# A change to a kernel

A Trainium2 kernel in Tile. Each change is traced through the code before it is run; then its result is given, and at the end why.

## The inputs

From the reference program:

~~~python
D_MODEL = 2048
BATCH = 1
SEQ = 256
DEPTH = 1
RWKV_HEAD_DIM = 64
RWKV_HEADS = (D_MODEL // 2) // RWKV_HEAD_DIM
RWKV_DIM = RWKV_HEADS * RWKV_HEAD_DIM
DECAY_LORA = 64
ICLR_LORA = 64
GATE_LORA = 160
ATTN_HEAD_DIM = 64
ATTN_Q_HEADS = (D_MODEL // 2) // ATTN_HEAD_DIM
ATTN_KV_HEADS = max(1, ATTN_Q_HEADS // 8)
ATTN_GROUP = ATTN_Q_HEADS // ATTN_KV_HEADS
WINDOW = 128
FFN_DIM = 4 * D_MODEL
NORM_EPS = 1e-6
RWKV_GN_EPS = 64e-5
N_BRANCHES = 2
RWKV_COLS = 3 * RWKV_DIM + DECAY_LORA + ICLR_LORA + GATE_LORA
ATTN_Q_COLS = ATTN_Q_HEADS * ATTN_HEAD_DIM
ATTN_KV_COLS = ATTN_KV_HEADS * ATTN_HEAD_DIM
ATTN_COLS = ATTN_Q_COLS + 2 * ATTN_KV_COLS
GATE_COLS = N_BRANCHES * D_MODEL
IN_COLS = RWKV_COLS + ATTN_COLS + GATE_COLS
kernel_name = "hybrid_rwkv7_swa_sink_alibi_block"
_first_inputs = setup_inputs
~~~

The reference program's inputs, by name, type and shape:

~~~text
x: float32 [1, 256, 2048]
c: float32 [1, 2048]
w_ada: float32 [1, 2048, 12288]
b_ada: float32 [1, 12288]
norm1_gain: float32 [1, 2048]
w_in: float32 [1, 2048, 8736]
b_in: float32 [1, 8736]
rwkv_mix: float32 [1, 3360]
rwkv_w0: float32 [1, 1024]
rwkv_w2: float32 [1, 64, 1024]
rwkv_a0: float32 [1, 1024]
rwkv_a2: float32 [1, 64, 1024]
rwkv_g2: float32 [1, 160, 1024]
rwkv_k_k: float32 [1, 1024]
rwkv_k_a: float32 [1, 1024]
rwkv_r_k: float32 [1, 16, 64]
rwkv_ln_w: float32 [1, 1024]
rwkv_ln_b: float32 [1, 1024]
attn_sinks: float32 [1, 16]
w_branch_rwkv: float32 [1, 1024, 2048]
w_branch_attn: float32 [1, 1024, 2048]
w_out: float32 [1, 2048, 2048]
norm2_gain: float32 [1, 2048]
w_up: float32 [1, 2048, 8192]
w_down: float32 [1, 8192, 2048]
final_gain: float32 [2048]
~~~

## The kernel

This version passes the check below. Parts that the changes do not touch are left out, as marked.

~~~python
import math
from contextlib import ExitStack
import numpy as np
import concourse.bass as bass
import concourse.tile as tile
from concourse import mybir
from concourse._compat import with_exitstack
F32 = mybir.dt.float32
F32R = mybir.dt.float32r
AF = mybir.ActivationFunctionType
ALU = mybir.AluOpType
AX = mybir.AxisListType
PSUM = bass.MemoryType.PSUM
P = 128
T = 256
D = 2048
KC = D // P
C = 1024
FFN = 4 * D
HQ = 16
WIN = 128
L = 64
RAWB = 3
# ... lines 24 to 29 stand in the diff
GN_EPS = 64e-5
KAPPA = -math.exp(-0.5)
O_R, O_K, O_V, O_WD, O_GD = 0, 1024, 2048, 3072, 3200
O_Q, O_AK, O_GR, O_GA = 3360, 4384, 4640, 6688
K_ID, K_BO, K_MT, K_B2, K_LV, K_DI, K_RS, K_ON, K_I16 = 0, 128, 256, 384, 386, 450, 834, 1094, 1222
K_N = 1478
def _constants():
    k = np.zeros((P, K_N), np.float32)
# ... lines 38 to 56 left out
    rs = np.ones((NCH, L + 1), np.float32)
# ... lines 58 to 62 left out
def hybrid_block(ctx: ExitStack, tc, x, c, w_ada, b_ada, norm1_gain, w_in, b_in, rwkv_mix, rwkv_w0,
# ... lines 64 to 67 left out
    V, S, G, TE = nc.vector, nc.scalar, nc.gpsimd, nc.tensor
    const = ctx.enter_context(tc.tile_pool(name="const", bufs=1))
    wp = ctx.enter_context(tc.tile_pool(name="wp", bufs=2))
    hp = ctx.enter_context(tc.tile_pool(name="hp", bufs=1))
    mm = ctx.enter_context(tc.tile_pool(name="mm", bufs=4, space=PSUM))
    ax = ctx.enter_context(tc.tile_pool(name="ax", bufs=4, space=PSUM))
    uid = [0]
    def nm(s):
        uid[0] += 1
        return f"{s}_{uid[0]}"
    def ps_mm():
        return mm.tile([P, 512], F32, tag="mm", name=nm("mm"))
    def ps_ax():
        return ax.tile([P, 512], F32, tag="ax", name=nm("ax"))
    kt = const.tile([P, K_N], F32, name="kt")
    nc.sync.dma_start(kt[:], consts)
    ident = kt[:, K_ID:K_ID + P]
    bones = kt[:, K_BO:K_BO + P]
    ones = kt[:, K_ON:K_ON + P]
    colA = const.tile([P, P], F32, name="colA")
    colB = const.tile([P, 72], F32, name="colB")
# ... lines 89 to 92 left out
    sc1 = const.tile([P, KC], F32, name="sc1")
    sh1 = const.tile([P, KC], F32, name="sh1")
    sc2 = const.tile([P, KC], F32, name="sc2")
    sh2 = const.tile([P, KC], F32, name="sh2")
    gtc = const.tile([P, 2 * KC], F32, name="gtc")
    kam = const.tile([P, 8], F32, name="kam")
    sinkb = const.tile([P, HQ], F32, name="sinkb")
    A_BR, A_BL, A_BQ, A_BK, A_BG, A_MX, A_ML, A_G1, A_C = 0, 24, 27, 35, 37, 69, 93, 96, 112
    B_W0, B_A0, B_KK, B_KA, B_RK, B_LW, B_LB, B_G2 = 0, 8, 16, 24, 32, 40, 48, 56
    mx_ctx = ExitStack()
# ... lines 103 to 111 stand in the diff
        nc.sync.dma_start(dst[r0:r0 + n, :], src.rearrange("(a b) -> a b", b=P))
    rows(rowA, A_C, c, 16)
    rows(rowA, A_G1, norm1_gain, 16)
    xt = [tl(n, (D,)) for n in ("yh", "yl")]
    for tb in range(2):
        nc.sync.dma_start(xt[tb][:], x[tb * P:(tb + 1) * P, :])
    rows(rowC, 0, b_ada, 96)
    rows(rowA, A_BR, b_in[0:3328], 26)
    nc.sync.dma_start(rowA[26:27, 0:32], b_in[3328:3360].rearrange("(a b) -> a b", a=1))
    rows(rowA, A_BQ, b_in[O_Q:O_Q + 42 * P], 42)
    rows(rowA, A_MX, rwkv_mix[0:3328], 26)
    nc.sync.dma_start(rowA[95:96, 0:32], rwkv_mix[3328:3360].rearrange("(a b) -> a b", a=1))
    for r0, src, n in ((B_W0, rwkv_w0, 8), (B_A0, rwkv_a0, 8), (B_KK, rwkv_k_k, 8),
                       (B_KA, rwkv_k_a, 8), (B_RK, rwkv_r_k, 8), (B_LW, rwkv_ln_w, 8),
                       (B_LB, rwkv_ln_b, 8), (B_G2, norm2_gain, 16)):
# ... lines 127 to 137 left out
    def ada_sum(acc, n, dst, c0, seg, gain):
        ps = ps_ax()
# ... lines 140 to 143 left out
        if gain is not None:
            V.scalar_tensor_tensor(o, in0=o, scalar=1.0, in1=gain[:, c0:c0 + n], op0=ALU.add, op1=ALU.mult)
    def ada_tile(seg, part, q):
        t = wp.tile([P, 4, 512], F32, tag="raw", bufs=RAWB, name=nm("ada"))
        nc.sync.dma_start(t[:], w_ada[q * 512:(q + 1) * 512, seg * D + part * 512:seg * D + (part + 1) * 512]
                          .rearrange("(a p) n -> p a n", p=P))
        return t
    def ada_pe(seg, part, dst, gain):
        pg = ps_ax()
        for q in range(4):
            t = ada_tile(seg, part, q)
            for a in range(4):
# ... lines 156 to 166 stand in the diff
                ck = cpad[:, 4 * q + a, 0:1]
                if q == 0 and a == 0:
                    V.tensor_scalar(acc[:], t[:, a, :], ck, None, op0=ALU.mult)
                else:
                    V.scalar_tensor_tensor(acc[:], in0=t[:, a, :], scalar=ck, in1=acc[:],
                                           op0=ALU.mult, op1=ALU.add)
            yield
        ada_sum(acc, 4, dst, 4 * part, seg, gain)
    def ada_vec(seg, dst, gain=None):
        for part in range(4):
            yield from ada_dve(seg, part, dst, gain)
# ... lines 178 to 180 left out
    def rows_of(dst, wide, cols):
        V.tensor_copy(wide[:], cols.unsqueeze(2).broadcast_to([P, KC, P]))
        for j in range(4):
            ps = ps_ax()
            for i in range(4):
                TE.matmul(ps[:, i * P:(i + 1) * P], lhsT=wide[:, 4 * j + i, :], rhs=ident, start=True, stop=True)
            S.copy(dst[:, j * 512:(j + 1) * 512], ps[:])
# ... lines 188 to 209 stand in the diff
            m = min(step, n - a)
            hi = wp.tile([P, m, width], F32R, tag="whi", bufs=4, name=nm("whi"))
            lo = wp.tile([P, m, width], F32R, tag="wlo", bufs=4, name=nm("wlo"))
            S.copy(hi[:], raw[:, a:a + m, :])
            V.tensor_tensor(lo[:], raw[:, a:a + m, :], hi[:].bitcast(F32), op=ALU.subtract)
            yield a, m, hi, lo
    def feed(w, k0, nk, c0, blocks, xh, xl, begin, end):
        width = sum(m for _, _, m in blocks)
        raw = wp.tile([P, nk, width], F32, tag="raw", bufs=RAWB, name=nm("raw"))
        nc.sync.dma_start(raw[:], w.rearrange("(kc p) n -> p kc n", p=P)[:, k0:k0 + nk, c0:c0 + width])
        for a, n, hi, lo in split(raw, nk, width):
            for kk in range(n):
                k = k0 + a + kk
                o = 0
                for ps, j, m in blocks:
                    for i, (wt, xx) in enumerate(((hi, xh), (hi, xl), (lo, xh))):
                        TE.matmul(ps[0:m, j * T:(j + 1) * T], lhsT=wt[:, kk, o:o + m], rhs=xx[:, k, :],
                                  start=(k == begin and i == 0 and j == 0), stop=(k == end and i == 2),
                                  skip_group_check=True)
                    o += m
        pulse()
    def cols_product(w, kblocks, c0, widths, xh, xl):
        ps = ps_mm()
        for k0 in range(0, kblocks, 8):
            feed(w, k0, 8, c0, [(ps, j, m) for j, m in enumerate(widths)], xh, xl, 0, kblocks - 1)
        return ps
    def rows_product(w, kb0, kblocks, c0, uh, ul):
        pss = [ps_mm(), ps_ax()]
        wv = w.rearrange("(kc p) n -> p kc n", p=P)
        for k0 in range(0, kblocks, 4):
            raw = wp.tile([P, 4, 512], F32, tag="raw", bufs=RAWB, name=nm("raw"))
            nc.sync.dma_start(raw[:], wv[:, kb0 + k0:kb0 + k0 + 4, c0:c0 + 512])
            for a, n, hi, lo in split(raw, 4, 512):
                for kk in range(n):
                    k = k0 + a + kk
                    for tb in range(2):
                        sl = slice(tb * P, (tb + 1) * P)
                        for i, (uu, wt) in enumerate(((uh, hi), (uh, lo), (ul, hi))):
                            TE.matmul(pss[tb][:], lhsT=uu[:, k, sl], rhs=wt[:, kk, :],
                                      start=(k == 0 and i == 0), stop=(k == kblocks - 1 and i == 2))
# ... lines 250 to 256 stand in the diff
        S.activation(dst, dst, AF.Sqrt)
        V.reciprocal(dst, dst)
    for tb in range(2):
        S.activation(sq[:], xt[tb][:], AF.Square, accum_out=st_s[:, tb:tb + 1])
    rstd_of(st_s[:, 2:4], st_s[:, 0:2], D, NORM_EPS)
    S.activation(xt[0][:], xt[0][:], AF.Copy, scale=st_s[:, 2:3])
    V.tensor_scalar(xt[1][:], xt[1][:], st_s[:, 3:4], None, op0=ALU.mult)
    for k2 in range(KC // 2):
        ps = ps_ax()
        for i in range(2):
            for tb in range(2):
# ... lines 268 to 272 left out
    ma = tl("ma", (KC, T))
    def flat(t, g=0):
        return t[:, 2 * g:2 * g + 2, :].rearrange("p a b -> p (a b)")
    def modulated(part):
        gemv = ada_pe if part == 0 else ada_dve
        yield from gemv(1, part, sc1, colA[:, A_G1:A_G1 + KC])
        yield from gemv(0, part, sh1, None)
        for k in range(4 * part, 4 * part + 4):
            t = xnT[k // 2][:, k % 2, :]
            V.tensor_scalar(t, t, sc1[:, k:k + 1], sh1[:, k:k + 1], op0=ALU.mult, op1=ALU.add)
            S.copy(hA[:, k, :], t)
            V.tensor_tensor(hB[:, k, :], t, hA[:, k, :].bitcast(F32), op=ALU.subtract)
    e_l, e_k = ps_mm(), ps_mm()
    e_q = [ps_mm(), ps_ax(), ps_ax(), ps_ax()]
    drain(modulated(0))
    for part in range(4):
        k0 = 4 * part
        if part < 3:
            bg.append(modulated(part + 1))
            rate["bg"] = RATE_ADA
        feed(w_in, k0, 4, O_WD, [(e_l, 0, P), (e_l, 1, P)], hA, hB, 0, KC - 1)
        feed(w_in, k0, 4, O_AK, [(e_k, 0, P), (e_k, 1, P)], hA, hB, 0, KC - 1)
        for q in range(2):
            feed(w_in, k0, 4, O_Q + 512 * q, [(e_q[2 * q + a], j, P) for a in range(2) for j in range(2)],
                 hA, hB, 0, KC - 1)
        for g in range(0, NGA, 2):
            ps = [ps_mm(), ps_ax()]
            feed(w_in, k0, 4, O_GA + 256 * g, [(ps[a], j, P) for a in range(2) for j in range(2)],
                 hA, hB, k0, k0 + 3)
            for a in range(2):
                o = flat(ma, g + a)
                if part == 0:
                    S.copy(o, ps[a][:])
# ... lines 306 to 319 left out
    tw = mx.tile([P, T], F32, name="tw")
    sgd = mx.tile([P, T], F32, name="sgd")
    sgd2 = mx.tile([32, T], F32, name="sgd2")
    ps = e_l
    shifted(tw, ps[:, 0:T], P, 24)
    S.activation(tw[0:L, :], tw[0:L, :], AF.Tanh)
    shifted(sgd, ps[:, T:2 * T], P, 25)
    S.activation(sgd[:], sgd[:], AF.Sigmoid)
    sgx = tl("sgx", (NCH, L + 1))
    G.memset(sgx[:, :, 0:1], 0.0)
    sbd = [[tl(f"sbd{i}{j}", (P,)) for j in range(2)] for i in range(2)]
    for i in range(2):
        for j in range(2):
            G.memset(sbd[i][j][:], 0.0)
    HS = [slice(0, L), slice(L, 2 * L)]
    def c4(t):
# ... lines 336 to 572 stand in the diff
            ps = cols_product(w_in, KC, off + ss * 256, [P, P], hA, hB)
            for i in range(2):
                b = 2 * ss + i
# ... lines 576 to 582 stand in the diff
        m = tl("m", (20,), 4)
        for hh in range(2):
            hs = slice(hh * L, (hh + 1) * L)
            ps = ps_ax()
            TE.matmul(ps[:, 0:P], lhsT=qT[hs, 0:P], rhs=kd[hs, kv, 0:P], start=True, stop=True)
            TE.matmul(ps[:, P:W3], lhsT=qT[hs, P:T], rhs=kd[hs, kv, :], start=True, stop=True)
            V.scalar_tensor_tensor(sT[:, hh, :], in0=kt[:, K_DI:K_DI + W3],
                                   scalar=-(2.0 ** (-(2 * qb + hh + 1) / 2.0)), in1=ps[:, 0:W3],
                                   op0=ALU.mult, op1=ALU.add)
        yield
        V.tensor_reduce(m[:, 0:2], sT[:, :, 0:P], axis=AX.X, op=ALU.max)
# ... lines 594 to 597 left out
        V.tensor_tensor(m2(0), m2(0), sk, op=ALU.max)
        V.tensor_scalar(m[:, 4:8], m[:, 0:4], -1.0, None, op0=ALU.mult)
        V.tensor_tensor(m2(2), sk, m2(0), op=ALU.subtract)
        S.activation(m[:, 8:12], m[:, 8:12], AF.Exp)
        for n in range(2):
            for hh in range(2):
                o = sT[:, hh, 0:P] if n == 0 else sT[:, hh, P:W3]
                i = 2 * n + hh
                S.activation(o, o, AF.Exp, bias=m[:, 4 + i:5 + i], scale=1.0, accum_out=m[:, 12 + i:13 + i])
        V.tensor_tensor(m[:, 12:16], m[:, 12:16], m[:, 8:12], op=ALU.add)
        V.reciprocal(m[:, 16:20], m[:, 12:16])
        for n in range(2):
            for hh in range(2):
                o = sT[:, hh, 0:P] if n == 0 else sT[:, hh, P:W3]
                i = 16 + 2 * n + hh
# ... lines 613 to 625 stand in the diff
            for kb in range(2):
                TE.matmul(po[hs, P:T], lhsT=vtok[:, kb, vs], rhs=pT[:, (1 + kb) * P:(2 + kb) * P],
                          start=(kb == 0), stop=(kb == 1))
        S.copy(yh[:, qb, :], po[:, 0:T])
        V.tensor_tensor(yl[:, qb, :], po[:, 0:T], yh[:, qb, :].bitcast(F32), op=ALU.subtract)
    def zipped(gens):
        gens = list(gens)
        while gens:
            for g in list(gens):
                try:
                    next(g)
                except StopIteration:
                    gens.remove(g)
# ... lines 639 to 647 stand in the diff
    for kv in range(2):
        for hh in range(2):
            G.tensor_copy(kd[HS[hh], kv, :], kvf[HS[kv], 0, :])
    ps = ps_ax()
    for kb in range(2):
        TE.transpose(ps[:, kb * P:(kb + 1) * P], kvf[:, 1, kb * P:(kb + 1) * P], ident)
# ... lines 654 to 667 stand in the diff
    bg.append(ada_vec(3, sh2))
    def gate(o_g, a_b, g):
        ps = cols_product(w_in, KC, o_g + g * 256, [P, P], hA, hB)
        t = tl("gr", (2, T), 8)
        for i in range(2):
            bc = a_b + 2 * g + i
            S.activation(t[:, i, :], ps[:, i * T:(i + 1) * T], AF.Sigmoid, bias=colA[:, bc:bc + 1], scale=1.0)
        return t
    rate["bg"] = RATE_BG
    rate["side"] = RATES[0]
    ps = cols_product(w_in, KC, O_WD + 256, [32], hA, hB)
    shifted(sgd2, ps[0:32, 0:T], 32, 26)
    S.activation(sgd2[:], sgd2[:], AF.Sigmoid)
    keyed(0)
    for g in range(NGA, 8):
        t = gate(O_GA, A_BG + 16, g)
        G.tensor_copy(flat(ma, g), flat(t))
    rate["side"] = RATES[1]
# ... lines 686 to 693 stand in the diff
    grs += [gate(O_GR, A_BG, g) for g in range(2, 4)]
    keyed(3)
    rate["side"] = RATES[2]
    grs += [gate(O_GR, A_BG, g) for g in range(4, 8)]
    print("side left", len(side))
    finish(side)
# ... lines 700 to 706 stand in the diff
        S.copy(flat(mhi, g), o)
        V.tensor_tensor(flat(mlo, g), o, flat(mhi, g).bitcast(F32), op=ALU.subtract)
    mx_ctx.close()
    ml = ctx.enter_context(tc.tile_pool(name="ml", bufs=1, reuse_waits="tile"))
    x1 = ml.tile([P, 2, D], F32, name="x1")
    for tb in range(2):
        nc.sync.dma_start(x1[:, tb, :], x[tb * P:(tb + 1) * P, :])
    acc = ml.tile([P, 2, D], F32, name="accd")
    x1T = ml.tile([P, KC, T], F32, tag="ug", bufs=2, name="x1T")
    wide = ml.tile([P, KC, P], F32, tag="fg", name="wide1")
    gt1 = ml.tile([P, D], F32, tag="gt", name="gt1")
# ... lines 718 to 723 left out
        for tb in range(2):
            t = ml.tile([P, 512], F32, tag="tt", bufs=2, name=nm("tt"))
# ... lines 726 to 740 left out
    S.copy(rb[:], ss2[:, 10:12].unsqueeze(2).broadcast_to([P, 2, P]))
    ps = ps_ax()
    for tb in range(2):
        TE.matmul(ps[:, tb * P:(tb + 1) * P], lhsT=rb[:, tb, :], rhs=ident, start=True, stop=True)
    rbc = ml.tile([P, T], F32, name="rbc")
    S.copy(rbc[:], ps[:, 0:T])
    hA = hp.tile([P, KC, T], F32R, tag="hA", name="h2_hi")
    hB = hp.tile([P, KC, T], F32R, tag="hB", name="h2_lo")
    for k in range(KC):
        V.scalar_tensor_tensor(x1T[:, k, :], in0=x1T[:, k, :], scalar=sc2[:, k:k + 1], in1=rbc[:],
                               op0=ALU.mult, op1=ALU.mult)
        S.activation(hA[:, k, :], x1T[:, k, :], AF.Identity, bias=sh2[:, k:k + 1], scale=1.0)
        V.scalar_tensor_tensor(hB[:, k, :], in0=x1T[:, k, :], scalar=sh2[:, k:k + 1],
                               in1=hA[:, k, :].bitcast(F32), op0=ALU.add, op1=ALU.subtract)
    bg.append(ada_vec(5, gtc[:, KC:]))
    rate['bg'] = 0.4
    NG = 8
    def up(g):
        u = ml.tile([P, 2, 8, T], F32R, tag="ug", bufs=2, name=nm("u"))
        for c2 in range(4):
            ps = cols_product(w_up, KC, g * 1024 + c2 * 256, [P, P], hA, hB)
            t = ml.tile([P, 512], F32, tag="tt", bufs=2, name=nm("tt"))
            uh = u[:, 0, 2 * c2:2 * c2 + 2, :].rearrange("p a b -> p (a b)")
            ul = u[:, 1, 2 * c2:2 * c2 + 2, :].rearrange("p a b -> p (a b)")
            S.activation(t[:], ps[:], AF.Relu)
            V.tensor_tensor(t[:], t[:], t[:], op=ALU.mult)
            S.copy(uh, t[:])
            V.tensor_tensor(ul, t[:], uh.bitcast(F32), op=ALU.subtract)
# ... lines 769 to 782 left out
                    t = ml.tile([P, 512], F32, tag="tt", bufs=2, name=nm("tt"))
# ... lines 784 to 799 left out
    for tb in range(2):
# ... lines 801 to 811 left out
def kernel(**inputs):
# ... lines 813 to 816 left out
    for name in _INS:
# ... lines 818 to 824 left out
        args.append(nc.dram_tensor(f"in_{name}_dram", a.shape, mybir.dt.from_np(a.dtype), kind="ExternalInput").ap())
    k = _constants()
    arrays["consts_dram"] = k
    args.append(nc.dram_tensor("consts_dram", k.shape, F32, kind="ExternalInput").ap())
    args.append(nc.dram_tensor("out_0_dram", (T, D), F32, kind="ExternalOutput").ap())
# ... lines 830 to 833 left out
~~~

## The check

Each version is built for the chip and then run in the instruction-level simulator with its race detector on. The run must end, and the outputs must be finite and agree with the reference within bounds. A version can fail by a data race, a semaphore race, a deadlock, NaN or inf, wrong values, a read of memory that it has not written, or a refusal by the build. The simulator fills memory that was never written with NaN and refuses most reads of bytes that still belong to an earlier tile. Tile gives a tile its slot at its first write; tiles of one tag take their slots in the order in which the code first writes them, while other ready work may be reordered; a deadlock over slots is found when the kernel is built.

## Change 1, to the kernel above

~~~diff
--- before.py
+++ after.py
@@ -24,6 +24,7 @@
 RATE_BG = 0.6
 RATE_ADA = 1.0
 NGA = 8
+WIDTH = 2
 RATES = [2.1, 1.4, 2.2]
 NCH = T // L
 NORM_EPS = 1e-6
@@ -103,9 +104,9 @@
     mx = mx_ctx.enter_context(tc.tile_pool(name="mx", bufs=1, reuse_waits="tile"))
     def tl(tag, shape=(T,), bufs=1, dt=F32):
         return mx.tile([P] + list(shape), dt, tag=tag, bufs=bufs, name=nm(tag))
-    rowA = tl("vt", (P,))
-    rowB = tl("bt", (P,))
-    rowC = tl("kt", (P,))
+    rowA = tl("vt", (P,), 2)
+    rowB = tl("bt", (P,), 2)
+    rowC = tl("kt", (P,), 2)
     G.memset(rowA[:], 0.0)
     G.memset(cpad[:], 0.0)
     def rows(dst, r0, src, n):
@@ -156,11 +157,11 @@
                 TE.matmul(pg[32 * a:32 * a + 32, :], lhsT=cpad[:, 4 * q + a, :], rhs=t[:, a, :],
                           start=(q == 0), stop=(q == 3))
             yield
-        acc = wp.tile([P, 512], F32, tag="acc", bufs=2, name=nm("acc"))
+        acc = wp.tile([P, 512], F32, tag="acc", bufs=1, name=nm("acc"))
         S.copy(acc[:], pg[:])
         ada_sum(acc, 4, dst, 4 * part, seg, gain)
     def ada_dve(seg, part, dst, gain):
-        acc = wp.tile([P, 512], F32, tag="acc", bufs=2, name=nm("acc"))
+        acc = wp.tile([P, 512], F32, tag="acc", bufs=1, name=nm("acc"))
         for q in range(4):
             t = ada_tile(seg, part, q)
             for a in range(4):
@@ -188,22 +189,25 @@
     bg, side = [], []
     rate = {"bg": 0.0, "side": 0.0}
     owed = {"bg": 0.0, "side": 0.0}
-    def advance(queue):
+    turn = [0]
+    def advance(queue, width=1):
         while queue:
+            turn[0] += 1
+            n = turn[0] % min(width, len(queue))
             try:
-                next(queue[0])
+                next(queue[n])
                 return
             except StopIteration:
-                queue.pop(0)
+                queue.pop(n)
     def pulse():
         for n, queue in (("bg", bg), ("side", side)):
             owed[n] += rate[n]
             while owed[n] >= 1.0:
                 owed[n] -= 1.0
-                advance(queue)
+                advance(queue, WIDTH if n == "side" else 1)
     def finish(queue):
         while queue:
-            advance(queue)
+            advance(queue, WIDTH if queue is side else 1)
     def split(raw, n, width):
         step = max(1, 1024 // width)
         for a in range(0, n, step):
@@ -250,7 +254,7 @@
             pulse()
         return pss
     st_s = tl("m", (20,), 4)
-    sq = tl("tt", (D,))
+    sq = tl("ma", (D,))
     xnT = [tl("gr", (2, T), 8) for _ in range(KC // 2)]
     def rstd_of(dst, ss, n, eps):
         V.tensor_scalar(dst, ss, 1.0 / n, eps, op0=ALU.mult, op1=ALU.add)
@@ -336,237 +340,241 @@
         return t.rearrange("p (c t) -> p c t", c=NCH)
     def chunk(c):
         return slice(c * L, (c + 1) * L)
-    def rwkv(ss, inp):
-        ar = tl("ar", (2, NCH, 2, L))
-        tt = tl("tt", (8, 2, P))
-        tok = {n: tl(n, (2, 2, P)) for n in ("vt", "bt", "kt")}
-        gT = tl("gT", (2, T))
-        bv = tl("bv", (2, T))
-        g4 = tl("g4", (2, 8))
-        scr = tc.dram_tile([2, 8, L, L], F32, name=nm("scr"))
-        for i in range(2):
-            b = 2 * ss + i
-            rT, kT, vT = inp["r", i], inp["k", i], inp["v", i]
-            def col(o):
-                return colB[:, o + b:o + b + 1]
-            lw = tl("lw", (3, P))
-            cl = slice(b * P, (b + 1) * P)
-            nc.sync.dma_start(lw[0:L, 0, :], rwkv_w2[:, cl])
-            nc.sync.dma_start(lw[L:P, 0, :], rwkv_a2[:, cl])
-            nc.sync.dma_start(lw[:, 1, :], rwkv_g2[0:P, cl])
-            nc.sync.dma_start(lw[0:32, 2, :], rwkv_g2[P:P + 32, cl])
-            p1 = ps_ax()
-            TE.matmul(p1[:, 0:T], lhsT=lw[0:L, 0, :], rhs=tw[0:L, :], start=True, stop=True)
-            p2 = ps_ax()
-            TE.matmul(p2[:, 0:T], lhsT=lw[L:P, 0, :], rhs=tw[L:P, :], start=True, stop=True)
-            p3 = ps_ax()
-            TE.matmul(p3[:, 0:T], lhsT=lw[:, 1, :], rhs=sgd[:], start=True, stop=False)
-            TE.matmul(p3[:, 0:T], lhsT=lw[0:32, 2, :], rhs=sgd2[:], start=False, stop=True)
-            S.activation(sgx[:, :, 1:], c4(p1[:, 0:T]), AF.Sigmoid, bias=col(B_W0), scale=1.0)
-            aT = tl("aT")
-            S.activation(aT[:], p2[:, 0:T], AF.Sigmoid, bias=col(B_A0), scale=1.0)
-            S.copy(gT[:, i, :], p3[:, 0:T])
-            cs = tl("cs", (NCH, L + 1))
-            V.tensor_tensor_scan(cs[:].rearrange("p c t -> p (c t)"), data0=kt[:, K_RS:K_RS + NCH * (L + 1)],
-                                 data1=sgx[:].rearrange("p c t -> p (c t)"), initial=0.0, op0=ALU.mult, op1=ALU.add)
-            gi = g4[:, i, :]
-            V.tensor_copy(gi[:, 0:NCH], cs[:, :, 32])
-            V.tensor_tensor(cs[:], cs[:], gi[:, 0:NCH].unsqueeze(2).broadcast_to([P, NCH, L + 1]), op=ALU.subtract)
-            eP = tl("eP", (NCH, L + 1))
-            S.activation(eP[:], cs[:], AF.Exp, scale=KAPPA)
-            eN = tl("eN")
-            S.activation(c4(eN[:]), cs[:, :, 1:], AF.Exp, scale=-KAPPA)
-            V.tensor_tensor(gi[:, 4:7], cs[:, 0:3, L], gi[:, 1:4], op=ALU.add)
-            S.activation(gi[:, 4:7], gi[:, 4:7], AF.Exp, scale=KAPPA)
-            kk = tl("kk")
-            S.activation(kk[:], kT[:], AF.Square, scale=col(B_KK))
-            pn = ps_ax()
-            for tb in range(2):
-                TE.matmul(pn[:, 2 * tb:2 * tb + 2], lhsT=kk[:, tb * P:(tb + 1) * P], rhs=kt[:, K_B2:K_B2 + 2],
-                          start=True, stop=True)
-            yield
-            rn = tl("rn", (4,))
-            V.tensor_scalar(rn[:], pn[:, 0:4], 1e-24, None, op0=ALU.max)
-            S.activation(rn[:], rn[:], AF.Sqrt)
-            V.reciprocal(rn[:], rn[:])
-            rx = tl("yn", (4, L), 2)
-            S.copy(rx[:], rn[:].unsqueeze(2).broadcast_to([P, 4, L]))
-            pn = ps_ax()
-            for tb in range(2):
-                TE.matmul(pn[:, tb * P:(tb + 1) * P],
-                          lhsT=rx[:, 2 * tb:2 * tb + 2, :].rearrange("p a b -> p (a b)"), rhs=ident,
-                          start=True, stop=True)
-            V.scalar_tensor_tensor(kk[:], in0=kT[:], scalar=col(B_KK), in1=pn[:, 0:T], op0=ALU.mult, op1=ALU.mult)
-            V.tensor_tensor(ar[:, i, :, 0, :], c4(kk[:]), eP[:, :, 0:L], op=ALU.mult)
-            bn = tl("bn")
-            V.scalar_tensor_tensor(bn[:], in0=kk[:], scalar=-1.0, in1=aT[:], op0=ALU.mult, op1=ALU.mult)
-            V.tensor_tensor(bn[:], bn[:], eN[:], op=ALU.mult)
-            km = tl("km")
-            S.activation(km[:], aT[:], AF.Identity, bias=kam[:, b:b + 1], scale=col(B_KA))
-            V.tensor_tensor(km[:], km[:], kT[:], op=ALU.mult)
-            ke = tl("ke")
-            V.tensor_tensor(ke[:], km[:], eN[:], op=ALU.mult)
-            V.tensor_tensor(ar[:, i, :, 1, :], c4(rT[:]), eP[:, :, 1:], op=ALU.mult)
-            V.scalar_tensor_tensor(km[:], in0=rT[:], scalar=col(B_RK), in1=km[:], op0=ALU.mult, op1=ALU.mult)
-            pbn = ps_ax()
-            TE.matmul(pbn[:, 0:T], lhsT=bones, rhs=km[:], start=True, stop=True)
-            V.tensor_tensor(bv[:, i, :], vT[:], pbn[:, 0:T], op=ALU.mult)
-            yield
-            mt = kt[:, K_MT:K_MT + P].rearrange("p (o n) -> p o n", o=1).broadcast_to([P, NCH, P])
-            for h in range(2):
-                pT = ps_ax()
-                for c in range(NCH):
-                    cp, p = c // 2, c % 2
-                    a2 = ar[HS[h], i, c].rearrange("p a b -> p (a b)")
-                    for ty, src in ((0, bn), (1, ke)):
-                        o = (cp * 2 + ty) * P
-                        TE.matmul(pT[HS[p], o:o + P], lhsT=src[HS[h], chunk(c)], rhs=a2, start=True, stop=True)
-                u0 = 4 * i + 2 * h
-                V.tensor_tensor(tt[:, u0:u0 + 2].rearrange("p u y n -> p (u y) n"),
-                                pT[:].rearrange("p (c n) -> p c n", c=NCH), mt, op=ALU.mult)
-            for p in range(2):
-                nc.sync.dma_start(scr[p, 4 * i:4 * i + 4].rearrange("u s t -> s u t"), tt[HS[p], 4 * i:4 * i + 4, 0, 0:L])
-            ptk = [ps_ax(), ps_ax()]
-            for n, (src, dst) in enumerate(((vT, "vt"), (bn, "bt"), (ke, "kt"))):
-                o = (n % 2) * T
-                for cp in range(2):
-                    TE.transpose(ptk[n // 2][:, o + cp * P:o + (cp + 1) * P], src[:, cp * P:(cp + 1) * P], ident)
-                S.copy(tok[dst][:, i].rearrange("p a b -> p (a b)"), ptk[n // 2][:, o:o + T])
-            yield
-        vt, bt, ktk = tok["vt"], tok["bt"], tok["kt"]
-        dd = tl("dd", (8, 2, L))
+    def rwkv(b, rT, kT, vT):
+        def col(o):
+            return colB[:, o + b:o + b + 1]
+        lw = tl("lw", (3, P))
+        cl = slice(b * P, (b + 1) * P)
+        RQ.dma_start(lw[0:L, 0, :], rwkv_w2[:, cl])
+        RQ.dma_start(lw[L:P, 0, :], rwkv_a2[:, cl])
+        RQ.dma_start(lw[:, 1, :], rwkv_g2[0:P, cl])
+        RQ.dma_start(lw[0:32, 2, :], rwkv_g2[P:P + 32, cl])
+        p1 = ps_ax()
+        TE.matmul(p1[:, 0:T], lhsT=lw[0:L, 0, :], rhs=tw[0:L, :], start=True, stop=True)
+        p2 = ps_ax()
+        TE.matmul(p2[:, 0:T], lhsT=lw[L:P, 0, :], rhs=tw[L:P, :], start=True, stop=True)
+        p3 = ps_ax()
+        TE.matmul(p3[:, 0:T], lhsT=lw[:, 1, :], rhs=sgd[:], start=True, stop=False)
+        TE.matmul(p3[:, 0:T], lhsT=lw[0:32, 2, :], rhs=sgd2[:], start=False, stop=True)
+        S.activation(sgx[:, :, 1:], c4(p1[:, 0:T]), AF.Sigmoid, bias=col(B_W0), scale=1.0)
+        aT = tl("aT")
+        S.activation(aT[:], p2[:, 0:T], AF.Sigmoid, bias=col(B_A0), scale=1.0)
+        gT = tl("gT", bufs=2)
+        S.copy(gT[:], p3[:, 0:T])
+        cs = tl("cs", (NCH, L + 1))
+        V.tensor_tensor_scan(cs[:].rearrange("p c t -> p (c t)"), data0=kt[:, K_RS:K_RS + NCH * (L + 1)],
+                             data1=sgx[:].rearrange("p c t -> p (c t)"), initial=0.0, op0=ALU.mult, op1=ALU.add)
+        g4 = tl("g4", (8,), 2)
+        V.tensor_copy(g4[:, 0:NCH], cs[:, :, 32])
+        V.tensor_tensor(cs[:], cs[:], g4[:, 0:NCH].unsqueeze(2).broadcast_to([P, NCH, L + 1]), op=ALU.subtract)
+        eP = tl("eP", (NCH, L + 1))
+        S.activation(eP[:], cs[:], AF.Exp, scale=KAPPA)
+        eN = tl("eN")
+        S.activation(c4(eN[:]), cs[:, :, 1:], AF.Exp, scale=-KAPPA)
+        V.tensor_tensor(g4[:, 4:7], cs[:, 0:3, L], g4[:, 1:4], op=ALU.add)
+        S.activation(g4[:, 4:7], g4[:, 4:7], AF.Exp, scale=KAPPA)
+        kk = tl("kk")
+        S.activation(kk[:], kT[:], AF.Square, scale=col(B_KK))
+        pn = ps_ax()
+        for tb in range(2):
+            TE.matmul(pn[:, 2 * tb:2 * tb + 2], lhsT=kk[:, tb * P:(tb + 1) * P], rhs=kt[:, K_B2:K_B2 + 2],
+                      start=True, stop=True)
+        rn = tl("rn", (4,))
+        V.tensor_scalar(rn[:], pn[:, 0:4], 1e-24, None, op0=ALU.max)
+        S.activation(rn[:], rn[:], AF.Sqrt)
+        V.reciprocal(rn[:], rn[:])
+        rx = tl("yn", (4, L), 2)
+        S.copy(rx[:], rn[:].unsqueeze(2).broadcast_to([P, 4, L]))
+        yield
+        pn = ps_ax()
+        for tb in range(2):
+            TE.matmul(pn[:, tb * P:(tb + 1) * P],
+                      lhsT=rx[:, 2 * tb:2 * tb + 2, :].rearrange("p a b -> p (a b)"), rhs=ident,
+                      start=True, stop=True)
+        V.scalar_tensor_tensor(kk[:], in0=kT[:], scalar=col(B_KK), in1=pn[:, 0:T], op0=ALU.mult, op1=ALU.mult)
+        ar = tl("ar", (NCH, 2, L), 2)
+        V.tensor_tensor(ar[:, :, 0, :], c4(kk[:]), eP[:, :, 0:L], op=ALU.mult)
+        bn = tl("bn")
+        V.scalar_tensor_tensor(bn[:], in0=kk[:], scalar=-1.0, in1=aT[:], op0=ALU.mult, op1=ALU.mult)
+        V.tensor_tensor(bn[:], bn[:], eN[:], op=ALU.mult)
+        km = tl("km")
+        S.activation(km[:], aT[:], AF.Identity, bias=kam[:, b:b + 1], scale=col(B_KA))
+        V.tensor_tensor(km[:], km[:], kT[:], op=ALU.mult)
+        ke = tl("ke")
+        V.tensor_tensor(ke[:], km[:], eN[:], op=ALU.mult)
+        V.tensor_tensor(ar[:, :, 1, :], c4(rT[:]), eP[:, :, 1:], op=ALU.mult)
+        V.scalar_tensor_tensor(km[:], in0=rT[:], scalar=col(B_RK), in1=km[:], op0=ALU.mult, op1=ALU.mult)
+        pbn = ps_ax()
+        TE.matmul(pbn[:, 0:T], lhsT=bones, rhs=km[:], start=True, stop=True)
+        bv = tl("bv", bufs=2)
+        V.tensor_tensor(bv[:], vT[:], pbn[:, 0:T], op=ALU.mult)
+        yield
+        tt = tl("tt", (4, 2, P), 2)
+        scr = tc.dram_tile([2, 4, L, L], F32, name=nm("scr"))
+        mt = kt[:, K_MT:K_MT + P].rearrange("p (o n) -> p o n", o=1).broadcast_to([P, NCH, P])
+        for h in range(2):
+            pT = ps_ax()
+            for c in range(NCH):
+                cp, p = c // 2, c % 2
+                a2 = ar[HS[h], c].rearrange("p a b -> p (a b)")
+                for ty, src in ((0, bn), (1, ke)):
+                    o = (cp * 2 + ty) * P
+                    TE.matmul(pT[HS[p], o:o + P], lhsT=src[HS[h], chunk(c)], rhs=a2, start=True, stop=True)
+            V.tensor_tensor(tt[:, 2 * h:2 * h + 2].rearrange("p u y n -> p (u y) n"),
+                            pT[:].rearrange("p (c n) -> p c n", c=NCH), mt, op=ALU.mult)
+        for p in range(2):
+            RQ.dma_start(scr[p].rearrange("u s t -> s u t"), tt[HS[p], :, 0, 0:L])
+        tok = []
+        ptk = [ps_ax(), ps_ax()]
+        for n, (src, tag) in enumerate(((vT, "vt"), (bn, "bt"), (ke, "kt"))):
+            dst = tl(tag, (2, P), 2)
+            o = (n % 2) * T
+            for cp in range(2):
+                TE.transpose(ptk[n // 2][:, o + cp * P:o + (cp + 1) * P], src[:, cp * P:(cp + 1) * P], ident)
+            S.copy(dst[:].rearrange("p a b -> p (a b)"), ptk[n // 2][:, o:o + T])
+            tok.append(dst)
+        vt, bt, ktk = tok
+        yield
+        dd = tl("dd", (4, 2, L), 2)
         G.memset(dd[:], 0.0)
-        a16 = tl("aT", (16, 16))
+        a16 = tl("a16", (16, 16))
         for q in range(4):
-            nc.sync.dma_start(a16[q * 16:(q + 1) * 16],
-                              scr[:].rearrange("p b s t -> (p b) s t")[:, 16 * q:16 * q + 16, 16 * q:16 * q + 16])
-        yield
-        x16 = tl("W", (2, 16, 16))
-        tmp = tl("kk")
-        V.tensor_copy(x16[0:L, 0].rearrange("p a b -> p (a b)"), kt[0:L, K_I16:K_I16 + 256])
+            RQ.dma_start(a16[q * 8:(q + 1) * 8],
+                         scr[:].rearrange("p b s t -> (p b) s t")[:, 16 * q:16 * q + 16, 16 * q:16 * q + 16])
+        yield
+        x16 = tl("x16", (2, 16, 16))
+        tmp = tl("tmp", (64,))
+        NI = 32
+        V.tensor_copy(x16[0:NI, 0].rearrange("p a b -> p (a b)"), kt[0:NI, K_I16:K_I16 + 256])
         for s in range(15):
             n, m = 15 - s, s + 1
-            t_ = tmp[0:L, 0:n * m].rearrange("p (n m) -> p n m", m=m)
-            V.tensor_tensor(t_, a16[0:L, s, m:16].unsqueeze(2).broadcast_to([L, n, m]),
-                            x16[0:L, 0, s:s + 1, 0:m].broadcast_to([L, n, m]), op=ALU.mult)
-            V.tensor_tensor(x16[0:L, 0, m:16, 0:m], x16[0:L, 0, m:16, 0:m], t_, op=ALU.add)
-        V.tensor_copy(x16[0:L, 1], x16[0:L, 0].rearrange("p a b -> p b a"))
-        scr2 = tc.dram_tile([4, 2, 16, 256], F32, name=nm("scr2"))
-        nc.sync.dma_start(scr2[:].rearrange("q p (b x) e -> (q p b) (x e)", x=2),
-                          x16[0:L].rearrange("p a b c -> p (a b c)"))
+            t_ = tmp[0:NI, 0:n * m].rearrange("p (n m) -> p n m", m=m)
+            V.tensor_tensor(t_, a16[0:NI, s, m:16].unsqueeze(2).broadcast_to([NI, n, m]),
+                            x16[0:NI, 0, s:s + 1, 0:m].broadcast_to([NI, n, m]), op=ALU.mult)
+            V.tensor_tensor(x16[0:NI, 0, m:16, 0:m], x16[0:NI, 0, m:16, 0:m], t_, op=ALU.add)
+        V.tensor_copy(x16[0:NI, 1], x16[0:NI, 0].rearrange("p a b -> p b a"))
+        scr2 = tc.dram_tile([4, 2, 8, 256], F32, name=nm("scr2"))
+        RQ.dma_start(scr2[:].rearrange("q p (b x) e -> (q p b) (x e)", x=2),
+                     x16[0:NI].rearrange("p a b c -> p (a b c)"))
         for p in range(2):
             for q in range(4):
-                nc.sync.dma_start(dd[p * L + 16 * q:p * L + 16 * q + 16, :, :, 16 * q:16 * q + 16]
-                                  .rearrange("t b x j -> t (b x) j"),
-                                  scr2[q, p].rearrange("b (t j) -> t b j", j=16))
-        yield
-        U8 = range(8)
-        lm = kt[:, K_LV:K_LV + L].rearrange("p (o n) -> p o n", o=1).broadcast_to([P, 8, L])
+                RQ.dma_start(dd[p * L + 16 * q:p * L + 16 * q + 16, :, :, 16 * q:16 * q + 16]
+                             .rearrange("t b x j -> t (b x) j"),
+                             scr2[q, p].rearrange("b (t j) -> t b j", j=16))
+        yield
+        U4 = range(4)
+        lm = kt[:, K_LV:K_LV + L].rearrange("p (o n) -> p o n", o=1).broadcast_to([P, 4, L])
         pW = ps_ax()
         for r in HS:
-            for u in U8:
+            for u in U4:
                 TE.matmul(pW[r, u * L:(u + 1) * L], lhsT=tt[r, u, 0, 0:L], rhs=dd[r, u, 0, :], start=True, stop=True)
-        W = tl("W", (8, L))
-        V.tensor_tensor(W[:], pW[:].rearrange("p (u n) -> p u n", u=8), lm, op=ALU.mult)
-        yield
-        pX = [ps_ax(), ps_ax()]
+        W = tl("W", (4, L), 2)
+        V.tensor_tensor(W[:], c4(pW[:, 0:T]), lm, op=ALU.mult)
+        yield
+        pX = ps_ax()
         for r in HS:
-            for u in U8:
-                us = slice(u * L, (u + 1) * L)
-                TE.matmul(pX[0][r, us], lhsT=dd[r, u, 1, :], rhs=W[r, u, :], start=True, stop=True)
-                TE.matmul(pX[1][r, us], lhsT=W[r, u, :], rhs=dd[r, u, 1, :], start=True, stop=True)
-        for x_ in range(2):
-            V.tensor_tensor(dd[:, :, x_, :], dd[:, :, x_, :], pX[x_][:].rearrange("p (u n) -> p u n", u=8), op=ALU.add)
-        yield
+            for u in U4:
+                TE.matmul(pX[r, 2 * u * L:(2 * u + 1) * L], lhsT=dd[r, u, 1, :], rhs=W[r, u, :], start=True, stop=True)
+                TE.matmul(pX[r, (2 * u + 1) * L:(2 * u + 2) * L], lhsT=W[r, u, :], rhs=dd[r, u, 1, :],
+                          start=True, stop=True)
+        d_ = dd[:].rearrange("p u x n -> p (u x n)")
+        V.tensor_tensor(d_, d_, pX[:], op=ALU.add)
+        yield
+        W = tl("W", (4, L), 2)
         pW = ps_ax()
+        lo_ = [slice(p * L, p * L + 32) for p in range(2)]
+        hi_ = [slice(p * L + 32, p * L + 64) for p in range(2)]
+        for p in range(2):
+            for u in U4:
+                TE.matmul(pW[hi_[p], u * 32:(u + 1) * 32], lhsT=tt[lo_[p], u, 0, 32:L], rhs=dd[lo_[p], u, 0, 0:32],
+                          start=True, stop=True)
+        for p in range(2):
+            S.copy(W[hi_[p], :, 0:32], pW[hi_[p], 0:P].rearrange("p (u n) -> p u n", u=4))
+        yield
         pV = ps_ax()
-        W = tl("W", (8, L))
         for p in range(2):
-            lo_, hi_ = slice(p * L, p * L + 32), slice(p * L + 32, p * L + 64)
-            for u in U8:
-                TE.matmul(pW[hi_, u * 32:(u + 1) * 32], lhsT=tt[lo_, u, 0, 32:L], rhs=dd[lo_, u, 0, 0:32],
+            for u in U4:
+                TE.matmul(pV[lo_[p], u * 32:(u + 1) * 32], lhsT=W[hi_[p], u, 0:32], rhs=dd[hi_[p], u, 1, 32:L],
                           start=True, stop=True)
-            S.copy(W[hi_, :, 0:32], pW[hi_, 0:256].rearrange("p (u n) -> p u n", u=8))
         for p in range(2):
-            lo_, hi_ = slice(p * L, p * L + 32), slice(p * L + 32, p * L + 64)
-            for u in U8:
-                TE.matmul(pV[lo_, u * 32:(u + 1) * 32], lhsT=W[hi_, u, 0:32], rhs=dd[hi_, u, 1, 32:L],
-                          start=True, stop=True)
-            S.copy(dd[lo_, :, 1, 32:L], pV[lo_, 0:256].rearrange("p (u n) -> p u n", u=8))
-        yield
-        pY = [ps_ax(), ps_ax()]
+            S.copy(dd[lo_[p], :, 1, 32:L], pV[lo_[p], 0:P].rearrange("p (u n) -> p u n", u=4))
+        yield
+        pY = ps_ax()
+        Sm = None
         for c in range(NCH):
             cp, p = c // 2, c % 2
             R = HS[p]
-            for i in range(2):
-                pR = ps_ax()
-                rs = tl("rs", (2, P), 3)
-                Sm = sbd[i][(c + 1) % 2]
+            pR = ps_ax()
+            rs = tl("rs", (2, P), 3)
+            for h in range(2):
+                TE.matmul(pR[R, chunk(h)], lhsT=tt[R, 2 * h + cp, 1, 0:L], rhs=vt[R, cp, chunk(h)],
+                          start=(h == 0), stop=(c == 0), skip_group_check=True)
+            if c:
+                TE.matmul(pR[R, 0:P], lhsT=ar[:, c, 0, :], rhs=Sm[:], start=False, stop=True,
+                          skip_group_check=True)
+            S.copy(rs[R, 0, :], pR[R, 0:P])
+            for h in range(2):
+                TE.matmul(pR[R, P + h * L:P + (h + 1) * L], lhsT=dd[R, 2 * h + cp, 1, :],
+                          rhs=rs[R, 0, chunk(h)], start=True, stop=True)
+            V.tensor_copy(rs[R, 1, :], pR[R, P:2 * P])
+            Sn = None
+            if c < NCH - 1:
+                Sn = sbd[b % 2][c % 2]
+                gc = g4[:, 4 + c:5 + c]
+                if c:
+                    Sg = tl("Sg", (L,), 2)
+                    for h in range(2):
+                        S.activation(Sg[HS[h], :], Sm[HS[h], HS[h]], AF.Copy, scale=gc[HS[h]])
+                o = slice(2 * P, 2 * P + L)
                 for h in range(2):
-                    TE.matmul(pR[R, chunk(h)], lhsT=tt[R, 4 * i + 2 * h + cp, 1, 0:L], rhs=vt[R, i, cp, chunk(h)],
-                              start=(h == 0), stop=(c == 0), skip_group_check=True)
-                if c:
-                    TE.matmul(pR[R, 0:P], lhsT=ar[:, i, c, 0, :], rhs=Sm[:], start=False, stop=True,
-                              skip_group_check=True)
-                S.copy(rs[R, 0, :], pR[R, 0:P])
+                    TE.matmul(pR[HS[h], o], lhsT=ktk[R, cp, chunk(h)], rhs=vt[R, cp, chunk(h)],
+                              start=True, stop=False)
                 for h in range(2):
-                    TE.matmul(pR[R, P + h * L:P + (h + 1) * L], lhsT=dd[R, 4 * i + 2 * h + cp, 1, :],
-                              rhs=rs[R, 0, chunk(h)], start=True, stop=True)
-                V.tensor_copy(rs[R, 1, :], pR[R, P:2 * P])
-                if c < NCH - 1:
-                    Sn = sbd[i][c % 2]
-                    gc = g4[:, i, 4 + c:5 + c]
+                    TE.matmul(pR[HS[h], o], lhsT=bt[R, cp, chunk(h)], rhs=rs[R, 1, chunk(h)],
+                              start=False, stop=True)
+                for h in range(2):
                     if c:
-                        Sg = tl("Sg", (L,), 2)
-                        for h in range(2):
-                            S.activation(Sg[HS[h], :], Sm[HS[h], HS[h]], AF.Copy, scale=gc[HS[h]])
-                    for h in range(2):
-                        o = slice(2 * P, 2 * P + L)
-                        TE.matmul(pR[HS[h], o], lhsT=ktk[R, i, cp, chunk(h)], rhs=vt[R, i, cp, chunk(h)],
-                                  start=True, stop=False)
-                        TE.matmul(pR[HS[h], o], lhsT=bt[R, i, cp, chunk(h)], rhs=rs[R, 1, chunk(h)],
-                                  start=False, stop=True)
-                        if c:
-                            V.scalar_tensor_tensor(Sn[HS[h], HS[h]], in0=pR[HS[h], o], scalar=gc[HS[h]],
-                                                   in1=Sg[HS[h], :], op0=ALU.mult, op1=ALU.add)
-                        else:
-                            V.tensor_scalar(Sn[HS[h], HS[h]], pR[HS[h], o], gc[HS[h]], None, op0=ALU.mult)
-                for h in range(2):
-                    o = slice(cp * P + h * L, cp * P + (h + 1) * L)
-                    u = 4 * i + 2 * h + cp
-                    TE.matmul(pY[i][R, o], lhsT=tt[R, u, 1, L:P], rhs=vt[R, i, cp, chunk(h)], start=(h == 0),
-                              stop=False, skip_group_check=True)
-                    TE.matmul(pY[i][R, o], lhsT=tt[R, u, 0, L:P], rhs=rs[R, 1, chunk(h)], start=False,
-                              stop=(c == 0), skip_group_check=True)
-                if c:
-                    TE.matmul(pY[i][R, cp * P:(cp + 1) * P], lhsT=ar[:, i, c, 1, :], rhs=Sm[:], start=False,
-                              stop=True, skip_group_check=True)
+                        V.scalar_tensor_tensor(Sn[HS[h], HS[h]], in0=pR[HS[h], o], scalar=gc[HS[h]],
+                                               in1=Sg[HS[h], :], op0=ALU.mult, op1=ALU.add)
+                    else:
+                        V.tensor_scalar(Sn[HS[h], HS[h]], pR[HS[h], o], gc[HS[h]], None, op0=ALU.mult)
+            for h in range(2):
+                o = slice(cp * P + h * L, cp * P + (h + 1) * L)
+                u = 2 * h + cp
+                TE.matmul(pY[R, o], lhsT=tt[R, u, 1, L:P], rhs=vt[R, cp, chunk(h)], start=(h == 0),
+                          stop=False, skip_group_check=True)
+                TE.matmul(pY[R, o], lhsT=tt[R, u, 0, L:P], rhs=rs[R, 1, chunk(h)], start=False,
+                          stop=(c == 0), skip_group_check=True)
+            if c:
+                TE.matmul(pY[R, cp * P:(cp + 1) * P], lhsT=ar[:, c, 1, :], rhs=Sm[:], start=False,
+                          stop=True, skip_group_check=True)
+            Sm = Sn
             yield
-        for i in range(2):
-            b = 2 * ss + i
-            bs = tl("bs", (NCH, 6), 2)
-            mv = tl("mv", (NCH, 2), 2)
-            for c in range(NCH):
-                V.bn_stats(bs[:, c, :], pY[i][:, chunk(c)])
-                V.bn_aggr(mv[:, c, :], bs[:, c, :])
-            rd = tl("rd", (NCH,), 2)
-            V.tensor_scalar(rd[:], mv[:, :, 1], GN_EPS, None, op0=ALU.add)
-            S.activation(rd[:], rd[:], AF.Sqrt)
-            V.reciprocal(rd[:], rd[:])
-            yn = tl("yn", (T,), 2)
-            for c in range(NCH):
-                V.tensor_scalar(yn[:, chunk(c)], pY[i][:, chunk(c)], mv[:, c, 0:1], rd[:, c:c + 1],
-                                op0=ALU.subtract, op1=ALU.mult)
-            pF = ps_ax()
-            for cp in range(2):
-                TE.transpose(pF[:, cp * P:(cp + 1) * P], yn[:, cp * P:(cp + 1) * P], ident)
-            yo = tl("yn", (T,), 2)
-            S.activation(yo[:], pF[:, 0:T], AF.Identity, bias=colB[:, B_LB + b:B_LB + b + 1],
-                         scale=colB[:, B_LW + b:B_LW + b + 1])
-            V.tensor_tensor(yo[:], yo[:], bv[:, i, :], op=ALU.add)
-            V.tensor_tensor(yo[:], yo[:], gT[:, i, :], op=ALU.mult)
-            S.copy(yrh[:, b, :], yo[:])
-            V.tensor_tensor(yrl[:, b, :], yo[:], yrh[:, b, :].bitcast(F32), op=ALU.subtract)
+        bs = tl("bs", (NCH, 6), 2)
+        mv = tl("mv", (NCH, 2), 2)
+        for c in range(NCH):
+            V.bn_stats(bs[:, c, :], pY[:, chunk(c)])
+            V.bn_aggr(mv[:, c, :], bs[:, c, :])
+        rd = tl("rd", (NCH,), 2)
+        V.tensor_scalar(rd[:], mv[:, :, 1], GN_EPS, None, op0=ALU.add)
+        S.activation(rd[:], rd[:], AF.Sqrt)
+        V.reciprocal(rd[:], rd[:])
+        yn = tl("yn", (T,), 2)
+        for c in range(NCH):
+            V.tensor_scalar(yn[:, chunk(c)], pY[:, chunk(c)], mv[:, c, 0:1], rd[:, c:c + 1],
+                            op0=ALU.subtract, op1=ALU.mult)
+        yield
+        pF = ps_ax()
+        for cp in range(2):
+            TE.transpose(pF[:, cp * P:(cp + 1) * P], yn[:, cp * P:(cp + 1) * P], ident)
+        yo = tl("yn", (T,), 2)
+        S.activation(yo[:], pF[:, 0:T], AF.Identity, bias=col(B_LB), scale=col(B_LW))
+        V.tensor_tensor(yo[:], yo[:], bv[:], op=ALU.add)
+        V.tensor_tensor(yo[:], yo[:], gT[:], op=ALU.mult)
+        S.copy(yr["hi"][:, b, :], yo[:])
+        V.tensor_tensor(yr["lo"][:, b, :], yo[:], yr["hi"][:, b, :].bitcast(F32), op=ALU.subtract)
+    yr = {}
+    RQ = nc.sync
     def keyed(ss):
         got = {}
         for name, off, a_b in (("k", O_K, 8), ("r", O_R, 0), ("v", O_V, 16)):
@@ -576,7 +584,8 @@
                 t = tl(f"in_{name}{i}")
                 shifted(t, ps[:, i * T:(i + 1) * T], P, a_b + b)
                 got[name, i] = t
-        side.append(rwkv(ss, got))
+        for i in range(2):
+            side.append(rwkv(2 * ss + i, got["r", i], got["k", i], got["v", i]))
     W3 = 3 * P
     def attention(qb, qT, sT):
         kv = (2 * qb) // 8
@@ -613,13 +622,12 @@
                 V.tensor_scalar(o, o, m[:, i:i + 1], None, op0=ALU.mult)
         yield
         po = ps_ax()
-        pTs = tl("dd", (2, W3))
         for hh in range(2):
             pt = ps_ax()
             for kb in range(3):
                 TE.transpose(pt[:, kb * P:(kb + 1) * P], sT[:, hh, kb * P:(kb + 1) * P], ident)
-            pT = pTs[:, hh, :]
-            S.copy(pT, pt[:, 0:W3])
+            pT = tl("gr", (W3,), 8)
+            S.copy(pT[:], pt[:, 0:W3])
             hs = slice(hh * L, (hh + 1) * L)
             vs = slice(kv * L, (kv + 1) * L)
             TE.matmul(po[hs, 0:P], lhsT=vtok[:, 0, vs], rhs=pT[:, 0:P], start=True, stop=True)
@@ -639,9 +647,9 @@
             yield
     yh = tl("yh", (8, T), dt=F32R)
     yl = tl("yl", (8, T), dt=F32R)
-    kd = tl("vt", (2, T))
-    kvf = tl("bt", (2, T))
-    vtok = tl("kt", (2, P))
+    kd = tl("ar", (2, T), 2)
+    kvf = tl("ar", (2, T), 2)
+    vtok = tl("vt", (2, P), 2)
     ps = e_k
     for i in range(2):
         S.activation(kvf[:, i, :], ps[:, i * T:(i + 1) * T], AF.Identity, bias=colA[:, A_BK + i:A_BK + i + 1], scale=1.0)
@@ -654,14 +662,13 @@
     S.copy(vtok[:].rearrange("p a b -> p (a b)"), ps[:, 0:2 * P])
     for q2 in range(4):
         ps = e_q[q2]
-        qT = tl(("gT", "bv")[q2 % 2], (2, T))
+        qT = tl("dd", (2, T), 2)
         for i in range(2):
             bq = A_BQ + 2 * q2 + i
             V.tensor_scalar(qT[:, i, :], ps[:, i * T:(i + 1) * T], colA[:, bq:bq + 1], 0.125,
                             op0=ALU.add, op1=ALU.mult)
         def pair(q2=q2, qT=qT):
-            sT = tl("tt", (2, 2, W3))
-            yield from zipped([attention(2 * q2 + i, qT[:, i], sT[:, i]) for i in range(2)])
+            yield from zipped([attention(2 * q2 + i, qT[:, i], tl("tt", (2, W3), 2)) for i in range(2)])
         side.append(pair())
     bg.append(ada_vec(2, gtc[:, 0:KC]))
     bg.append(ada_vec(4, sc2, colB[:, B_G2:B_G2 + KC]))
@@ -686,8 +693,8 @@
     for g in range(8):
         ps = cols_product(w_branch_attn, 8, g * 256, [P, P], yh, yl)
         V.tensor_tensor(flat(ma, g), ps[:], flat(ma, g), op=ALU.mult)
-    yrh = tl("yh", (8, T), dt=F32R)
-    yrl = tl("yl", (8, T), dt=F32R)
+    yr["hi"] = tl("yh", (8, T), dt=F32R)
+    yr["lo"] = tl("yl", (8, T), dt=F32R)
     keyed(1)
     grs = [gate(O_GR, A_BG, g) for g in range(2)]
     keyed(2)
@@ -700,7 +707,7 @@
     mhi = hp.tile([P, KC, T], F32R, tag="hA", name="m_hi")
     mlo = hp.tile([P, KC, T], F32R, tag="hB", name="m_lo")
     for g in range(8):
-        ps = cols_product(w_branch_rwkv, 8, g * 256, [P, P], yrh, yrl)
+        ps = cols_product(w_branch_rwkv, 8, g * 256, [P, P], yr["hi"], yr["lo"])
         o = flat(grs[g])
         V.tensor_tensor(o, ps[:], o, op=ALU.mult)
         V.tensor_tensor(o, o, flat(ma, g), op=ALU.add)
~~~

### Trace

1. The diff in order.
 - `WIDTH = 2` is new.
 - `rowA/rowB/rowC` (tags vt, bt, kt) get 2 slots.
 - Tag acc in `wp` drops from 2 buffers to 1.
 - `advance` gains a width and a shared counter `turn`. `pulse` and `finish` pass `WIDTH` for the side queue.
 - `sq` moves from tag tt to tag ma.
 - `rwkv` handles one block `b` per generator. Tags ar, tt, dd, vt, bt, kt, gT, bv, g4 and W have 2 slots of half size. a16, x16 and tmp are new tags, and DMAs go through `RQ`.
 - `keyed` appends two generators.
 - `attention` takes `pT` from tag gr. kd and kvf move to ar, vtok to vt, and qT to dd with 2 slots.
 - `pair` takes two sT tiles from tag tt with 2 slots.
 - `yr` is a dict filled later.

2. Row tiles. With shape (P,) and bufs 2, the vt slot is sized by the largest tile (2,P) at 1 KiB, so the tag takes 2 KiB, against (2,2,P) at 2 KiB before. Each row tile has one user at a time. The `memset` of rowA writes it under its own name. This closes.

3. acc with one buffer. Could a second ada generator need acc while the first holds it? In `ada_dve` acc lives across the four yields. bg advances with width 1, so `turn % 1 = 0` and queue[0] always runs to its end before queue[1]. Within `modulated` the two gemv calls are sequential. One buffer serves them, so the question closes.

4. sq is written only in the norm before `ma` is first written in part 0. D = 2048 floats is 8 KiB and ma is 16 KiB. This closes.

5. Space. tt is 2 × 4096 B against 8192 B. dd is 2 × 2048 against 4096, ar is the same total, and W is 2 × 1024 against 2048. New are a16 1024, x16 2048, tmp 256 and about 128 for g4. acc gives back 2048. The growth is near 1.4 KiB and the total cannot be formed from the printed lines.

6. How the side queue advances. `rate["side"] = RATES[0] = 2.1` before the first `cols_product` that serves it, and the side rate is 0.0 until then. The first pulse makes owed 2.1, so the `while owed[n] >= 1.0` loop runs twice in a row with no bg call between. `turn` takes values k and k+1, and `n = turn % min(2, len(queue))` with four pairs queued takes both 0 and 1. So after the first pulse pair0 and pair1 have each run one stage, in some order. bg calls change which comes first, not that both run.

7. What one stage of a pair is. The `yield` of `zipped` stands at the indentation of the while body, so one `next` runs both attentions up to their first yield. Each attention writes two ax tiles (`ps = ps_ax()` for hh = 0, 1) by matmul. Each ps is then read by `V.scalar_tensor_tensor(sT[:, hh, :], ... in1=ps[:, 0:W3])`, the first write of sT. One pair thus makes four ax tiles and two sT tiles.

8. Question: do four sT tiles of two live pairs fit in tag tt? `tl("tt", (2, W3), 2)` gives two slots, 3072 B used out of 4096 B each. Take pair0 first. Its two sT fill both slots. They are read in stage 2 (exp, scaling) and in stage 3 by `TE.transpose(pt[...], sT[:, hh, ...], ident)`. So they are released only after stage 3, the third advance of pair0. In the old version each pair used one tt slot too, but its advance kept queue[0] until it ended, so a pair's stage 1 was always traced after the previous pair's stage 3.

9. Follow pair1's stage 1, traced before pair0's stage 3. Its four score tiles need ax slots, and each is held until its sT write. That write has no tt slot until pair0's sT are released. Pool ax has `bufs=4`. Pair0's stage 3 begins with `po = ps_ax()` and `pt = ps_ax()`. Tiles of tag ax are first written in code order, so po and pt come after pair1's four. With all four slots held by pair1's scores, po and pt get none. The ring is: pair1 score slot → sT of pair1 → tt slot → pair0's transposes → ax slot → pair1 score slot.

10. Question: could the scheduler reorder around it? Other ready work may move. Moving po or pt ahead of pair1's scores would break first-write order within the tag. Pair0's stage 2 uses no PSUM, so it can run, but it does not release sT. Nothing else frees a tt slot, since no other tt user is traced earlier and still live. If n = 1 comes first, the roles swap and the same ring forms, with pair1 holding tt and pair0's four scores holding ax.

11. Does the qT change loosen this? qT has dd slots for two of four tiles. `e_q[2]` and `e_q[3]` sit in ax and stay until qT2 and qT3 are written. qT2 waits for pair0's stage 1 matmuls to finish reading qT0, which two free ax slots allow. qT3 waits for qT1, read by the eight matmuls of pair1's four score tiles. While e_q[3] holds one ax slot only three scores fit, and none of those is released for lack of a tt slot. That is a second way into the same stall.

12. The rwkv generators, briefly. kk, tag with one slot, is written in the first stage and used in the second after a new `pn = ps_ax()`. With block b+1's first stage traced between, its kk waits for block b's second stage, whose pn follows b+1's pn in ax order, and b+1's pn reads b+1's kk. A like ring is possible there, but it comes after the attention pairs.

13. The shared `turn` could also let a later block reach `sbd[b % 2]` alongside another of the same parity. That would be wrong values at most, and it lies behind the stall. The new x16 steps write rows 0:32 before reading them, and a16 is filled by four DMAs of 8 partitions each, 32 in all.

14. Weighing: the tt/ax ring in steps 8 to 10 follows from the first side pulse and fixed slot counts, independent of timing. It would be met when slots are assigned at build time, before any numeric effect. The forecast is a deadlock over slots.

Verdict before the run: it deadlocks (chance of passing: 6 in 100).

### Result

The version deadlocked.

~~~text
DeadlockException: Deadlock detected!
Tile x16_525_3913 (needed by I-3915, InstTensorCopy from kernel.py::448) is waiting for a slot of tag 'x16' of pool 'mx' (bufs=1); all of that tag's slots are held by x16_502_3700.
Tile lw_421_3218 (needed by I-3219, InstDMACopy from kernel.py::348) is waiting for a slot of tag 'lw' of pool 'mx' (bufs=1); all of that tag's slots are held by lw_407_3179.
Tile dd_274_2263 (needed by I-2264, InstTensorScalarPtr from kernel.py::668) is waiting for a slot of tag 'dd' of pool 'mx' (bufs=2); all of that tag's slots are held by dd_272_2257, dd_273_2260.
Tile tt_287_2317 (needed by I-2323, InstTensorScalarPtr from kernel.py::598) is waiting for a slot of tag 'tt' of pool 'mx' (bufs=2); all of that tag's slots are held by tt_279_2297, tt_280_2298.
Tile ax_294_2333 (needed by I-2334, InstMatmult from kernel.py::596) is waiting for a slot of tag 'ax' of pool 'ax' (bufs=4); all of that tag's slots are held by ax_290_2320, ax_291_2324, ax_293_2329, ax_33_201.
Tile kk_431_3246 (needed by I-3247, InstActivation from kernel.py::377) is waiting for a slot of tag 'kk' of pool 'mx' (bufs=1); all of that tag's slots are held by kk_417_3207.
Tile acc_405_3172 (needed by I-3175, InstTensorScalarPtr from kernel.py::170) is waiting for a slot of tag 'acc' of pool 'wp' (bufs=1); all of that tag's slots are held by acc_298_2367.
Tile whi_450_3341 (needed by I-3343, InstTensorCopy from kernel.py::217) is waiting for a slot of tag 'whi' of pool 'wp' (bufs=4); all of that tag's slots are held by whi_400_3110, whi_402_3138, whi_437_3261, whi_439_3289.
Tile raw_472_3465 (needed by I-3466, InstDMACopy from kernel.py::223) is waiting for a slot of tag 'raw' of pool 'wp' (bufs=3); all of that tag's slots are held by ada_406_3173, ada_454_3397, raw_449_3339.
If the tiles on a line above must be live at the same time, raise bufs= for their tag or give some of them another tag.
  line 837, in kernel: with tile.TileContext(nc) as tc:
~~~

## Trying a fix

Step 11 found it, with step 8's slots: `tt_287` is pair1's first `sT`, blocked by pair0's `tt_279`, `tt_280`; `ax_290`, `ax_291`, `ax_293` are its scores, `ax_33` is `e_q[3]`, awaiting `dd_274`. Pairs must run whole, and step 12's `kk` needs a fixed stagger.

~~~diff
--- before.py
+++ after.py
@@ -25,5 +25,5 @@
 RATE_ADA = 1.0
 NGA = 8
-WIDTH = 2
+WIDTH = 1
 RATES = [2.1, 1.4, 2.2]
 NCH = T // L
@@ -585,6 +585,9 @@
                 shifted(t, ps[:, i * T:(i + 1) * T], P, a_b + b)
                 got[name, i] = t
-        for i in range(2):
-            side.append(rwkv(2 * ss + i, got["r", i], got["k", i], got["v", i]))
+        def woven(gens):
+            next(gens[0])
+            yield
+            yield from zipped(gens)
+        side.append(woven([rwkv(2 * ss + i, got["r", i], got["k", i], got["v", i]) for i in range(2)]))
     W3 = 3 * P
     def attention(qb, qT, sT):
~~~

Each attention pair now ends before the next starts. Two rwkv blocks still alternate, the second one stage behind, so one slot of kk, aT, bn, ke and a16 suffices; two pY and one pR fit in ax. A woven pair takes 16 advances against 15, so the in_ tiles are read before `keyed` rewrites them. The SBUF total near the limit and untested block arithmetic, hidden behind the deadlock, remain the risks. Chance of passing: 77 in 100.

The patched version passed the check.

The run confirms that the ring is gone; the patched version was not run on a chip. For the check it cures the fault: pairs run whole and the blocks of one `keyed` call still alternate. It gives up overlap between pairs and across `keyed` calls, and idles `turn`. A rule in `advance` that keeps pairs alone was another place. Neither hunk was tested alone, so the weave is not proven necessary. The try's "`kk` needs a fixed stagger" holds only while two blocks alternate: blocks run whole, one after the other, would not meet step 12's ring. That `ax_33` is `e_q[3]` is likely, since the numbering crosses left-out lines.

## Why change 1 failed

The deciding rule comes from the check's text: tiles of one tag are first written in the order in which the code writes them. So no scheduling can move the older pair's `po` and `pt` ahead of the younger pair's scores. Before the change `advance` kept `queue[0]` until it ended, so a pair's transposes were traced before the next pair's scores, and none of those scores stood ahead of them in tag ax.

On a chip. The build stops while the instructions are being ordered, so no program exists and nothing reaches a chip.

The trace in hindsight. The forecast was right, and steps 6 to 8 and 11 decided it, with step 9's chain behind them: two live pairs, four tt tiles for two slots, and transposes queued behind later scores. Step 9's "With all four slots held by pair1's scores" is false: the message shows three scores and `ax_33`, with the fourth score itself waiting. Step 10's "pair0's four scores holding ax" repeats that count for the other order, where qT3 would wait for qT0, read by pair0's scores, and `e_q[3]` would again keep one slot. Step 11 had exactly that picture, but called it "a second way". Its chain was the one met, closing together with tt.
Step 5's "about 128 for g4" is false: two slots of (8,) take 64 B, as the one (2, 8) tile did, so before any padding the growth from its list is 1280 B, 1.25 KiB. It bears on nothing here.
Step 12's ring was not run separately. The kk and x16 lines do not show it, since any one-slot tag behind the first stall can wait on one older tile. In the patched version the second block runs one stage behind the first, so kk is read before the next block writes it. Step 13's parity doubt was not run; there the two live blocks always differ in parity.

To carry over. When a change interleaves generators that used to run one after another, count for each tag the tiles live across a yield in both. Then check whether the older one's releasing stage needs a slot of any tag queued behind the younger one's tiles.
